# A change to a kernel

A Trainium2 kernel in raw Bass. Each change is traced through the code before it is run; then its result is given, and at the end why.

## The inputs

From the reference program:

~~~python
D_MODEL = 2048
BATCH = 1
SEQ = 1024
DEPTH = 1
DEC_BATCH = 8
DEC_SEQ = 1
PAST_LEN = 1024
PAGE_SIZE = 128
N_META = 16
POOL_WINDOWS = (2, 4, 8, 16)
N_POOL_GROUPS = len(POOL_WINDOWS)
POOL_W = D_MODEL // 2
POOL_GROUP = POOL_W // N_POOL_GROUPS
POOL_PAD = max(POOL_WINDOWS) - 1
ATTN_W = D_MODEL // 2
HEAD_DIM = 128
N_HEADS = ATTN_W // HEAD_DIM
N_KV_HEADS = 2
GQA_GROUP = N_HEADS // N_KV_HEADS
N_IDX_HEADS = 16
IDX_DIM = 64
TOPK_MAX = 256
Q_BLOCK = 128
D_MIX = POOL_W + ATTN_W
SPLIT_WIDTHS = (POOL_W, POOL_W, N_HEADS * HEAD_DIM, N_KV_HEADS * HEAD_DIM, N_KV_HEADS * HEAD_DIM,
                ATTN_W, N_IDX_HEADS * IDX_DIM, IDX_DIM, N_IDX_HEADS)
D_IN_PROJ = sum(SPLIT_WIDTHS)
RMS_EPS = 1e-6
kernel_name = 'hymba_pool_dsa_alibi_step'
_drawn_inputs = setup_inputs
def setup_inputs(seed: int = 0) -> dict:
    key = jax.random.key(seed)
    ks = jax.random.split(key, 14)
    n_pages = PAST_LEN // PAGE_SIZE
    n_used = DEC_BATCH * n_pages
    n_phys = n_used + max(1, n_used // 4)
    nrm = jax.random.normal
    page_table = jax.random.permutation(ks[0], n_phys)[:n_used].reshape(DEC_BATCH, n_pages).astype(jnp.int32)
    return {
        'x_prompt': nrm(ks[1], (BATCH, SEQ, D_MODEL), jnp.float32),
        'x_sample': nrm(ks[2], (DEC_BATCH, DEC_SEQ, D_MODEL), jnp.float32),
        'cache_k': nrm(ks[3], (DEPTH, n_phys, PAGE_SIZE, N_KV_HEADS, HEAD_DIM), jnp.float32),
        'cache_v': nrm(ks[4], (DEPTH, n_phys, PAGE_SIZE, N_KV_HEADS, HEAD_DIM), jnp.float32),
        'cache_idx_k': nrm(ks[5], (DEPTH, n_phys, PAGE_SIZE, IDX_DIM), jnp.float32),
        'state_pool': nrm(ks[6], (DEPTH, DEC_BATCH, POOL_PAD, POOL_W), jnp.float32),
        'page_table': page_table,
        'meta_tokens': nrm(ks[7], (N_META, D_MODEL), jnp.float32),
        'norm_g': 1.0 + 0.1 * nrm(ks[8], (DEPTH, D_MODEL), jnp.float32),
        'w_in': nrm(ks[9], (DEPTH, D_MODEL, D_IN_PROJ), jnp.float32) * D_MODEL ** -0.5,
        'w_pool': nrm(ks[10], (DEPTH, N_POOL_GROUPS, POOL_GROUP, POOL_GROUP), jnp.float32) * POOL_GROUP ** -0.5,
        'pool_scale': 1.0 + 0.1 * nrm(ks[11], (DEPTH, POOL_W), jnp.float32),
        'w_out': nrm(ks[12], (DEPTH, D_MIX, D_MODEL), jnp.float32) * D_MIX ** -0.5,
        'final_norm_g': 1.0 + 0.1 * nrm(ks[13], (D_MODEL,), jnp.float32),
    }
def setup_inputs(seed=0):
    import zlib
    import numpy as np
    out = dict(_drawn_inputs(seed))
    spreads = {}
    factors = {}
    for name, (base, spread) in spreads.items():
        noise = np.random.default_rng([zlib.crc32(name.encode()), seed]).standard_normal(out[name].shape)
        drawn = base * np.exp(spread * noise) if base else spread * noise
        out[name] = jnp.asarray(drawn.astype(out[name].dtype))
    for name, factor in factors.items():
        out[name] = (out[name] * factor).astype(out[name].dtype)
    return out
~~~

## The kernel

This version passes the check below. Parts that the changes do not touch are left out, as marked.

~~~python
from contextlib import ExitStack
import concourse.bass as bass
import numpy as np
from concourse import mybir
F32 = mybir.dt.float32
F32R = mybir.dt.float32r
I32 = mybir.dt.int32
ALU = mybir.AluOpType
ACT = mybir.ActivationFunctionType
AX = mybir.AxisListType
D = 2048
META, SEQ, NSAMP = 16, 1024, 8
L = META + SEQ
T = L + NSAMP
NTILE = -(-T // 128)
TAIL = L - 128 * (NTILE - 1)
POOLW, GROUP, PAD = 1024, 256, 15
HEADS, KVH, HD = 8, 2, 128
# ... lines 19 to 26 left out
KT = D // 128
HALF = KT // 2
NMAIN = C_QI // 128
NQI = IH * ID // 128
NOUT = D // 128
CHUNKS = [(0, 350), (350, 350), (700, T - 700)]
BANK = 512
# ... lines 34 to 45 left out
def keys_of(i):
    return min(128 * (i + 1), L)
# ... lines 48 to 70 left out
def build(nc, io):
# ... lines 72 to 78 left out
    def x_parts(i):
        if i == 0:
            return [(0, META, meta[:, :]), (META, 128 - META, xp[0, 0:128 - META, :])]
        lo = 128 * i - META
        if i < NTILE - 1:
            return [(0, 128, xp[0, lo:lo + 128, :])]
        return [(0, TAIL, xp[0, lo:SEQ, :]), (TAIL, NSAMP, xs_[:, 0, :])]
    X_PARTS = [len(x_parts(i)) for i in range(NTILE)]
    with ExitStack() as top:
        def sem(name):
            return top.enter_context(nc.semaphore(name))
        def sb(name, shape, dt=F32, ctx=top):
            return ctx.enter_context(nc.sbuf_tensor(name, shape, dt))
        ps = top.enter_context(nc.psum_tensor("ps", [128, 8, BANK], F32))
        psf = ps[:, :, :].rearrange("p b c -> p (b c)")
# ... lines 94 to 96 left out
        wraw = sb("wraw", [128, 4, HALF, 128])
        whi = sb("whi", [128, 2, HALF, 128], F32R)
        wlo = sb("wlo", [128, 2, HALF, 128], F32R)
        with ExitStack() as c1:
            opart = sb("opart", [128, HALF, 2, T], F32R, c1)
# ... lines 102 to 112 left out
            with ExitStack() as c2:
                oattn = sb("oattn", [128, HALF, 2, T], F32R, c2)
        with ExitStack() as c1:
            fh = sb("fh", [128, 2, 3, D], F32, c1)
# ... lines 117 to 120 left out
        with ExitStack() as c1:
# ... lines 122 to 125 left out
            khi0 = sb("khi0", [128, 2, HALF, ID + IH], F32R, c1)
            klo0 = sb("klo0", [128, 2, HALF, ID + IH], F32R, c1)
        stage = sb("stage", [128, 2, T])
        score = sb("score", [128, sum(keys_of(i) for i in TOPK_TILES)])
# ... lines 130 to 183 left out
        SOFF = {i: sum(keys_of(j) for j in TOPK_TILES if j < i) for i in TOPK_TILES}
# ... lines 185 to 193 left out
        orow1 = stage
        ring = stage[:, :, :].rearrange("p s t -> p (s t)")[:, 0:4 * BANK].rearrange("p (s c) -> p s c", c=BANK)
        def score_of(i):
            return score[:, SOFF[i]:SOFF[i] + keys_of(i)]
        S = {}
        for name in (
# ... lines 200 to 207 left out
                     "p_turned", "pt_copied", "amax", "aexp", "abias", "normed0", "normed1", "inverse", "dist_made",
# ... lines 209 to 213 left out
                     "lw_hi", "lw_lo", "o_kept", "o_mm", "oa_hi", "oa_lo", "op_hi", "op_lo", "ow_hi", "ow_lo",
# ... lines 215 to 218 left out
        block = top.enter_context(nc.Block())
        B_MAIN = 1 + NQI
        B_OUT = B_MAIN + NMAIN
# ... lines 222 to 231 left out
        def before(n):
            return max(m for m in range(n) if pair(m) == pair(n))
        def loads(n):
            return sum(pair(m) == pair(n) for m in range(n + 1))
        def load_half(q, n, s, src, width=128, add1=0, guard=True):
            p = pair(n)
            if guard:
                q.wait_ge(S["w_lo"], 2 * before(n) + s + 1 + 4 * add1)
            q.dma_start(wraw[:, 2 * p + s, :, 0:width],
                        src[s * HALF * 128:(s + 1) * HALF * 128, :].rearrange("(k p) n -> p k n", p=128)
                        ).then_inc(S[f"w_in{2 * p + s}"], 16)
        def load_block(q, n, src, width=128, i=None, guard=True):
            for s in range(2):
                load_half(q, n, s, src, width, 0 if i is None else i, guard)
        def split_hi(act, n, s, width=128, i=None, first=False):
# ... lines 247 to 252 left out
            nc.scalar.activation(hi[:, s, :, 0:width], wraw[:, 2 * p + s, :, 0:width],
                                 ACT.Copy).then_inc(S["w_hi"], 1)
# ... lines 255 to 261 left out
        def project(pe, n, width=128, i=None, first=False):
            add2, add4 = (0, 0) if i is None else (2 * i, 4 * i)
            if not first:
                pe.wait_ge(S["evac"], before(n) + 1 + add2)
            for s in range(2):
                pe.wait_ge(S["w_lo"], 2 * n + s + 1 + add4)
                for a in range(s * HALF, s * HALF + HALF):
                    last = step(n, a, width)
                last.then_inc(S["w_used"], 1)
        def step(n, a, width=128, chunks=range(len(CHUNKS))):
            s, k = divmod(a, HALF)
            hi, lo = (whi, wlo) if n else (khi0, klo0)
            for w, parts in ((hi, (ahi, alo)), (lo, (ahi,))):
                for m in parts:
                    for c in chunks:
                        t0, tn = CHUNKS[c]
                        last = nc.tensor.matmul(ps[0:width, 3 * pair(n) + c, 0:tn], w[:, s, k, 0:width],
                                                m[:, a, t0:t0 + tn],
# ... lines 280 to 290 left out
        IUNITS = [(i, h, k) for i in TOPK_TILES for h in range(2) for k in range(IH // 2)]
        QUNITS = [(i, h) for i in TOPK_TILES for h in range(2)]
        def steps_of(first, count):
            return [("step", n, a) for n in range(first, first + count) for a in range(KT)]
        def indexer_order():
            steps = steps_of(B_MAIN, NX1)
            order, early = steps[:HALF], steps[HALF:]
            done, cost = 0, [keys_of(i) + 200 for i, _, _ in IUNITS]
            for u in range(len(IUNITS)):
                order.append(("head", u))
                until = len(early) * sum(cost[:u + 1]) // sum(cost)
                order += early[done:until]
                done = until
            return order
        def samples_order():
            steps = steps_of(B_MAIN + NX1, NX - NX1)
            order, done = [], 0
            for count, what in ((8, ("turn", 0)), (2, ("logit", 0)), (3, ("turn", 1)), (2, ("logit", 1)),
                                (3, ("turn", 2)), (2, ("logit", 2)), (3, ("turn", 3)), (2, ("logit", 3)),
                                (4, ("sum", 0))):
                order += steps[done:done + count] + [what]
                done += count
            return order + steps[done:]
        def weights_at(n, a):
            return {HALF - 1: 0, KT - 1: 1}.get(a)
        def step_among(pe, n, a):
            if a == 0:
                pe.wait_ge(S["evac"], before(n) + 1)
            if a % HALF == 0:
                pe.wait_ge(S["w_lo"], 2 * n + a // HALF + 1)
            last = step(n, a)
            if a % HALF == HALF - 1:
# ... lines 323 to 338 left out
        def load_index_keys(q, j, half):
# ... lines 340 to 344 left out
            for b in range(2):
                for k, page in enumerate(page_ids(q, 2 * j + b, first, NPAGES // 2)):
                    q.dma_start(iload[:, j % 2, first + k, b, :], cik[0, bass.ds(page, 1), :, :].rearrange("o s d -> (o s) d")
                                ).then_inc(S[f"ik{half}_in{j % 2}"], 16)
        OUT_CHUNKS = [(0, 384), (384, 384), (768, T - 768)]
        PARTS = NOUT * len(OUT_CHUNKS)
# ... lines 351 to 363 left out
        def load_pages(q, src, b, i):
            for k, page in enumerate(page_ids(q, b)):
                q.dma_start(slot(i)[:, k, :], src[0, bass.ds(page, 1), :, :, :].rearrange("o s d e -> (o s) (d e)")
                            ).then_inc(S[f"page_in{i}"], 16)
        def load_keys(q, b):
            if b == 0:
                q.wait_ge(S["kv_out"], 16 * 6)
            if b == 1:
                q.wait_ge(S["abias"], 4 * KVH * 4)
            if b in (2, 3):
                q.wait_ge(S["pv_mm"], blocks_to(len(AUNITS)))
# ... lines 375 to 383 left out
        def evacuate(act, n, width=128, i=None, func=None, first=False, stored=True, scale=1.0):
# ... lines 385 to 389 left out
            f = func or ACT.Copy
            b = 3 * pair(n)
            nc.scalar.activation(stage[0:width, p, 0:700].rearrange("p (c t) -> p c t", c=2),
                                 ps[0:width, b:b + 2, 0:350], f, scale=scale)
            nc.scalar.activation(stage[0:width, p, 700:T], ps[0:width, b + 2, 0:T - 700],
                                 f, scale=scale).then_inc(S["evac"], 1)
        def store_block(act, n, dst, width=128, i=None):
            p = parity(n)
            add2 = 0 if i is None else 2 * i
            act.wait_ge(S["evac"], n + 1 + add2)
            act.dma_start(dst, stage[0:width, p, :]).then_inc(S[f"stored{p}"], 16)
        ATILES = [8, 7, 6, 5, 4, 3, 2, 1, 0]
        AUNITS = [(i, g) for i in ATILES for g in range(KVH)]
        NHEAD = 4 * len(AUNITS)
        LAG = 6
        def prob_of(u):
            return prob0 if u % 2 == 0 else prob1
        def back_blocks(k):
# ... lines 408 to 428 stand in the diff
                    order.append(waiting)
# ... lines 430 to 466 stand in the diff
            return max(uses(n) for n in range(B_OUT) if parity(n) == p)
        def out_weights(q, m, first=False):
            if not first:
                q.wait_ge(S["ow_lo"], m - 1)
            q.dma_start(wraw[:, m % 2, :, :],
                        w_out[0, 0:POOLW, 128 * m:128 * m + 128].rearrange("(k p) n -> p k n", p=128)
                        ).then_inc(S[f"w_in{m % 2}"], 16)
        def late_weights(q, j):
            if j < 2:
                q.wait_ge(S["ow_lo"], NOUT - 1 + j)
            elif j < 4:
                q.wait_ge(S["sv_used"], 3)
            else:
                q.wait_ge(S["lw_lo"], j - 3)
            n = j % NOUT
            q.dma_start(wraw[:, j % 4, :, :],
                        w_out[0, POOLW:D, 128 * n:128 * n + 128].rearrange("(k p) n -> p k n", p=128)
                        ).then_inc(S[f"w_in{j % 4}"], 16)
        def out_hi(act, m):
            act.wait_ge(S[f"w_in{m % 2}"], 16 * (loaded_blocks(0) + m // 2 + 1))
            nc.scalar.activation(whi[:, m % 2, :, :], wraw[:, m % 2, :, :], ACT.Copy).then_inc(S["ow_hi"], 1)
# ... lines 488 to 491 left out
        def late_hi(act, j):
            act.wait_ge(S[f"w_in{j % 4}"], 16 * (loaded_blocks(j % 4 // 2) + (NOUT // 2 if j % 4 < 2 else 0) + j // 4 + 1))
            if j < 2:
                act.wait_ge(S["o_mm"], 3 * (NOUT - 1 + j))
            else:
                act.wait_ge(S["l_mm"], j - 1)
            nc.scalar.activation(whi[:, j % 2, :, :], wraw[:, j % 4, :, :], ACT.Copy).then_inc(S["lw_hi"], 1)
        def late_lo(dve, j):
            dve.wait_ge(S["lw_hi"], j + 1)
            nc.vector.tensor_tensor(wlo[:, j % 2, :, :], wraw[:, j % 4, :, :], whi[:, j % 2, :, :].bitcast(F32),
                                    ALU.subtract).then_inc(S["lw_lo"], 1)
        def fill_act(act, n, c, k):
            if k < HALF - 1:
                return
            t0, tn = OUT_CHUNKS[c]
            act.wait_ge(S["o_mm"], 3 * n + c + 1)
            if c == 0 and n < 2:
# ... lines 509 to 515 stand in the diff
                else:
                    late_hi(act, n + 2 - NOUT)
                act.wait_ge(S["o_kept"], 3 * n + 3)
                act.dma_start(part_d[128 * n:128 * n + 128, :], stage[:, n % 2, :]).then_inc(S[f"stored{n % 2}"], 16)
        def fill_dve(dve, n, c, k):
            if k == HALF - 1 and c == len(OUT_CHUNKS) - 1:
                if n + 2 < NOUT:
                    out_lo(dve, n + 2)
                else:
                    late_lo(dve, n + 2 - NOUT)
        def fill_sp(sp, n, c, k):
            if c == 0 and k == 0:
                if n + 2 < NOUT:
                    out_weights(sp, n + 2)
                else:
                    late_weights(sp, n + 2 - NOUT)
        def fill_pe(pe, n, c, k):
            t0, tn = OUT_CHUNKS[c]
            if c == 0 and k == 0:
# ... lines 535 to 545 stand in the diff
        def score_bank(k, w):
            return 0 if k % 2 == 0 else 2048 - (w - 2 * BANK if w > 2 * BANK else 0)
        SAMPLE_BANKS = (0, 1, 2, 5)
        sout = skt[0:HEADS, :, :].rearrange("p a (j c) -> p (a j) c", c=BANK)
        def sample_out(b):
            return ps[0:HEADS, SAMPLE_BANKS[b // 2], 256 * (b % 2):256 * (b % 2) + 256]
        def blocks_to(u):
            return sum(i + 1 for i, _ in AUNITS[:u])
        def tiles_of(c):
            return [t for t in range(3 * c, 3 * c + 3)]
        def x_count(c):
            return sum(X_PARTS[c::3]) + sum(X_PARTS[3 * c:3 * c + 3])
        def dist_of(i):
            if i in SOFF:
                return score_of(i)
            return dist01[:, 128 * (i * (i + 1) // 2):128 * (i * (i + 1) // 2) + keys_of(i)]
        def page_ids(q, b, first=0, count=NPAGES):
            at = b * NPAGES + first
            _, ids = nc.values_load_multi_w_load_instructions(
                pages[0:1, at:at + count], engines=[q.engine], min_val=0, max_val=NPHYS - 1)
            return ids
        @block.sync
        def _(sp):
            sp.dma_start(cst[:, :], consts[:, 0:K_S]).then_inc(S["cst_in"], 16)
            sp.dma_start(pages[:, :], ptab.rearrange("(o b) k -> o (b k)", o=1)).then_inc(S["pages_in"], 16)
            for i in range(NTILE):
                if i >= 3:
                    sp.wait_ge(S["x_turned"], 4 * (i - 2))
                for r0, n, src in x_parts(i):
                    sp.dma_start(xt[r0:r0 + n, i % 3, :], src).then_inc(S[f"x_in{i % 3}"], 16)
# ... lines 576 to 672 left out
            def load_z(u):
                i, g = AUNITS[u]
# ... lines 675 to 691 left out
            def store_kv():
                sp.wait_ge(S["kvtok_kept0"], (NTILE + 1) // 2)
                sp.wait_ge(S["kvtok_kept1"], NTILE // 2)
                keys, values = io["new_k_prompt"][0, 0], io["new_v_prompt"][0, 0]
                sp.dma_start(keys[0:full].rearrange("(t p) g d -> p t (g d)", p=128), ktok[:, :, :]).then_inc(S["kv_out"], 16)
                sp.dma_start(keys[full:L].rearrange("t g d -> t (g d)"), ktail[0:TAIL, :]).then_inc(S["kv_out"], 16)
                sp.dma_start(io["new_k_sample"][0, :, 0].rearrange("b g d -> b (g d)"), ktail[TAIL:TAIL + NSAMP, :]
                             ).then_inc(S["kv_out"], 16)
                sp.dma_start(values[0:full].rearrange("(t p) g d -> p t (g d)", p=128), vtok[:, 0:NTILE - 1, :]
                             ).then_inc(S["kv_out"], 16)
                sp.dma_start(values[full:L].rearrange("t g d -> t (g d)"), vtok[0:TAIL, NTILE - 1, :]
# ... lines 703 to 705 left out
            for what, *x in prompt_order():
                if what == "operand" and x[0] + 2 < HALF:
                    load_operand(x[0] + 2)
                if what == "fill":
                    fill_sp(sp, *x)
                if what != "soft":
# ... lines 712 to 718 left out
                if v is not None:
                    i, g = AUNITS[v]
# ... lines 721 to 725 left out
                    if v + 2 < len(AUNITS):
# ... lines 727 to 729 left out
                if k == 63:
                    sp.wait_ge(S["abias"], 4 * KVH * 7)
# ... lines 732 to 736 left out
            for what, *x in sample_order():
                if what == "fill":
                    fill_sp(sp, *x)
                if what == "keys" and x[0] % (2 * KVH) == KVH and x[0] // KVH + 1 < NSAMP:
# ... lines 741 to 746 left out
            with nc.allow_non_contiguous_dma(reason="32-byte rows"):
                sp.wait_ge(S["sgated"], 1)
                sp.dma_start(mixt[POOLW:D, L:T].rearrange("(h p) t -> p h t", p=128), osamp[:, :, :]
                             ).then_inc(S["os_stored"], 16)
            sp.wait_ge(S["os_stored"], 16)
            for p in range(2):
                sp.wait_ge(S[f"o_stored{p}"], 16 * len(AUNITS[p::2]))
            for k in range(4):
                load_late_operand(k)
            for what, *x in last_order():
                if what == "fill":
                    fill_sp(sp, *x)
                if what == "operand" and x[0] + 4 < HALF:
                    load_late_operand(x[0] + 4)
            def load_part(j):
                c, n = divmod(j, NOUT)
                t0, tn = OUT_CHUNKS[c]
# ... lines 764 to 793 stand in the diff
                for q in range(4):
                    act.wait_ge(S["x_turned"], 4 * i + q + 1)
                    c = cols_of(i)
                    nc.scalar.activation(ahi[:, 4 * q:4 * q + 4, 128 * i:128 * i + c],
                                         ps[:, TBANKS[q], :].rearrange("p (k t) -> p k t", k=4)[:, :, 0:c],
                                         ACT.Copy).then_inc(S["a_hi"], 1)
            for i in range(NTILE):
                n = cols_of(i)
                act.wait_ge(S[f"x_in{i % 3}"], 16 * sum(X_PARTS[i % 3:i + 1:3]))
                if i:
                    act.wait_ge(S["x_sqrt"], i)
                nc.scalar.activation(xsq[0:n, :], xt[0:n, i % 3, :], ACT.Square,
                                     accum_out=nst[0:n, 0, i:i + 1]).then_inc(S["x_sq"], 1)
                act.wait_ge(S["x_rms"], i + 1)
                nc.scalar.activation(nst[0:n, 3, i:i + 1], nst[0:n, 2, i:i + 1], ACT.Sqrt).then_inc(S["x_sqrt"], 1)
                if i:
                    turned_hi(i - 1)
# ... lines 811 to 829 left out
            nc.scalar.activation(khi[:, :], relub[:, :], ACT.Copy).then_inc(S["ki_hi"], 1)
            def query_hi(n):
# ... lines 832 to 836 left out
                nc.scalar.activation(qst[:, n % 2, :, 0:c], qraw[:, :, 0:c], ACT.Copy).then_inc(S["q_hi"], 1)
            query_hi(0)
            act.wait_ge(S["ki_lo"], 1)
            for what, *x in indexer_order():
# ... lines 841 to 848 left out
                rows, w = rows_of(i), keys_of(i)
# ... lines 850 to 854 left out
            for what, *x in samples_order():
                if what == "step":
                    step_act(act, *x)
                if what == "turn":
# ... lines 859 to 862 left out
                    nc.scalar.activation(ikt[:, 0:PAST], psf[:, 3072:3072 + PAST], ACT.Copy).then_inc(S["ik_copied"], 1)
# ... lines 864 to 877 left out
            nc.scalar.activation(ulrow[:, :], psf[0:PAD + NSAMP, 3072:4096], ACT.Copy).then_inc(S["ul_kept"], 1)
            act.wait_ge(S["st_summed"], 1)
            nc.scalar.activation(sst[:, :, :], psf[:, 3072:3072 + 64].rearrange("p (c b) -> p c b", b=NSAMP),
                                 ACT.Copy).then_inc(S["st_kept"], 1)
# ... lines 882 to 884 left out
            def pool_group(g, i2, func, first=False, heads=None):
                for q in range(4):
# ... lines 887 to 892 left out
                    if q == 0:
# ... lines 894 to 897 left out
                        nc.scalar.activation(psg[:, :], psc[:, bass.ds(g * 2, 2)], ACT.Copy).then_inc(S["psg_kept"], 1)
# ... lines 899 to 905 left out
                for x in range(6):
                    m, c = divmod(x, 3)
                    t0, tn = CHUNKS[c]
                    act.wait_ge(S["p_mm"], g * 6 + x + 1)
                    nc.scalar.activation(pt[:, m, t0:t0 + tn], ps[:, 6 + x % 2, 0:tn], ACT.Identity,
                                         scale=psg[:, m:m + 1]).then_inc(S["p_scaled"], 1)
            groups = POOLW // GROUP
            pool_group(0, 0, ACT.Copy, first=True, heads=0)
            with act.Fori(1, 2) as g:
                pool_group(g, g * 2, ACT.Copy, heads=4)
            with act.Fori(2, groups - 1) as g:
                pool_group(g, g * 2, ACT.Copy)
            for q in range(4):
# ... lines 919 to 921 left out
                r0 = (n - B_MAIN) * 128
                store_block(act, n, proj[r0:r0 + 128, :])
# ... lines 924 to 934 left out
            for x in range(6):
                m, c = divmod(x, 3)
                t0, tn = CHUNKS[c]
                act.wait_ge(S["p_mm"], g * 6 + x + 1)
                nc.scalar.activation(pt[:, m, t0:t0 + tn], ps[:, 6 + x % 2, 0:tn], ACT.Identity,
                                     scale=psc[:, g * 2 + m:g * 2 + m + 1]).then_inc(S["p_scaled"], 1)
            for n in range(B_GRP + 4 * groups, B_OUT):
# ... lines 942 to 944 left out
                r0 = (n - B_MAIN) * 128
                store_block(act, n, proj[r0:r0 + 128, :])
# ... lines 947 to 950 left out
            nc.scalar.activation(akh[:, :, :], kin[:, :, 0:L], ACT.Copy).then_inc(S["ak_hi"], 1)
            def query_parts(s):
# ... lines 953 to 956 left out
                nc.scalar.activation(qh[:, s % 2, :, 0:c], qin[:, :, 0:c], ACT.Copy).then_inc(S["aq_hi"], 1)
            query_parts(0)
            nc.scalar.activation(knew[:, :, :], kin[:, :, L:T], ACT.Copy).then_inc(S["knew_kept"], 1)
            for i in range(0, NTILE, 2):
                n = cols_of(i)
                act.wait_ge(S["kv_turned"], i + 1)
                nc.scalar.activation(key_rows(i)[0:n, :], ps[0:n, i % 6, 0:KVH * HD], ACT.Copy)
                nc.scalar.activation(vtok[0:n, i, :], ps[0:n, i % 6, KVH * HD:2 * KVH * HD],
                                     ACT.Copy).then_inc(S["kvtok_kept0"], 1)
            out_hi(act, 0)
            out_hi(act, 1)
            def operand_hi(k):
                act.wait_ge(S[f"operand_in{k % 2}"], 16 * (k // 2 + 1))
                nc.scalar.activation(opart[:, k, 0, :], orow1[:, k % 2, :], ACT.Copy).then_inc(S["op_hi"], 1)
            for what, *x in prompt_order():
                if what == "operand":
                    operand_hi(*x)
                if what == "fill":
                    fill_act(act, *x)
                if what == "turn":
                    v, j, t = x
                    i = AUNITS[v][0]
# ... lines 979 to 983 left out
                    nc.scalar.activation(pts[0:kn, t % 2, 0:w], ps[0:kn, 6 + t % 2, 0:w], ACT.Copy
                                         ).then_inc(S["pt_copied"], 1)
                if what != "soft":
                    continue
                k = x[0]
                if k < NHEAD and k % (4 * KVH) == 4 * KVH - 3 and k // (4 * KVH) + 1 < NTILE:
                    query_parts(k // (4 * KVH) + 1)
                if 1 <= k <= NHEAD:
                    u, r = divmod(k - 1, 4)
                    n, w = rows_of(AUNITS[u][0]), keys_of(AUNITS[u][0])
                    act.wait_ge(S["amax"], k)
                    p = prob_of(u)[0:n, r, 0:w]
                    h = 4 * AUNITS[u][1] + r
                    nc.scalar.activation(p, p, ACT.Exp, bias=ast[0:n, 0, u % NPROB, r:r + 1], scale=slope(h),
                                         accum_out=ast[0:n, 1, u % NPROB, r:r + 1]).then_inc(S["aexp"], 1)
                if k % 2 and 3 <= k < NHEAD + 2:
                    u, r = divmod(k - 2, 4)
                    n, w = rows_of(AUNITS[u][0]), keys_of(AUNITS[u][0])
                    act.wait_ge(S["inverse"], (k - 1) // 2)
                    p = prob_of(u)[0:n, r, 0:w]
                    nc.scalar.activation(p, p, ACT.Copy, scale=ast[0:n, 2, u % NPROB, r:r + 1]).then_inc(S["normed1"], 1)
            for what, *x in sample_order():
                if what == "fill":
                    fill_act(act, *x)
                if what == "keys" and x[0] < NSAMP * KVH:
                    m = x[0]
                    act.wait_ge(S["sk_turned"], m + 1)
                    if m == 0:
                        act.wait_ge(S["p_turned"], blocks_to(len(AUNITS)))
                    if m >= 2:
                        act.wait_ge(S["sqk"], m - 1)
                    nc.scalar.activation(skt[:, m % 2, :], psf[:, 2048 + 1024 * (m % 2):3072 + 1024 * (m % 2)],
                                         ACT.Copy).then_inc(S["sk_copied"], 1)
                if what == "keys" and x[0] == NSAMP * KVH:
# ... lines 1018 to 1021 left out
                if what == "probs":
                    act.wait_ge(S["sp_turned"], 1)
                    for p in range(2):
                        act.wait_ge(S[f"o_stored{p}"], 16 * len(AUNITS[p::2]))
                    nc.scalar.activation(spt[:, 0:NPAGES, :], ps[:, 7, :].rearrange("p (j r) -> p j r", r=64), ACT.Copy)
                    nc.scalar.activation(spt[0:1, NPAGES, :], ps[0:1, 4, 0:64], ACT.Copy).then_inc(S["spt_copied"], 1)
                if what == "values" and x[0] % 2:
                    j = x[0] // 2
                    act.wait_ge(S["sv_used"], 2 * j + 2)
                    nc.scalar.activation(sout[:, j, :], ps[0:HEADS, SAMPLE_BANKS[j], :], ACT.Copy).then_inc(S["so_copied"], 1)
            def late_operand_hi(k):
                act.wait_ge(S["sv_used"], NSAMP)
                act.wait_ge(S[f"operand_in{k % 4}"], 16 * ((HALF // 2 if k % 4 < 2 else 0) + k // 4 + 1))
                nc.scalar.activation(oattn[:, k, 0, :], orow2[:, k % 4, :], ACT.Copy).then_inc(S["oa_hi"], 1)
            for what, *x in last_order():
                if what == "fill":
                    fill_act(act, *x)
                if what == "operand":
                    late_operand_hi(*x)
            def squares(t, c0, c1, row):
                c, n = t // 3, cols_of(t)
                done = t + (3 if c == 2 and c0 else 0)
                if done:
                    act.wait_ge(S["squared"], done)
                act.wait_ge(S["h_added"], NOUT * c + c1 // 128)
                nc.scalar.activation(sqj[0:n, c0:c1], fh[0:n, c % 2, t % 3, c0:c1], ACT.Square,
# ... lines 1048 to 1051 left out
            def store_y(i):
                act.wait_ge(S["f_done"], i + 1)
                for r0, n, _ in x_parts(i):
                    if i == 0 and r0 == 0:
                        continue
                    if i == NTILE - 1 and r0:
                        dst = io["y_sample"][:, 0, :]
                    else:
                        lo = 128 * i - META + r0
                        dst = io["y_prompt"][0, lo:lo + n, :]
                    act.dma_start(dst, fh[r0:r0 + n, i // 3 % 2, i % 3, :]).then_inc(S[f"y_out{min(i // 3, 1)}"], 16)
            EARLY_COLS = 12 * 128
            for j in range(PARTS):
                c, n = divmod(j, NOUT)
# ... lines 1066 to 1075 left out
            for t in tiles_of(2):
                squares(t, EARLY_COLS, D, 0)
            roots(2)
            for t in tiles_of(2):
# ... lines 1080 to 1083 left out
        @block.vector
        def _(dve):
# ... lines 1086 to 1091 left out
            def turned_lo(i):
                for q in range(4):
# ... lines 1094 to 1096 left out
                    nc.vector.tensor_tensor(alo[:, 4 * q:4 * q + 4, out],
                                            ps[:, TBANKS[q], :].rearrange("p (k t) -> p k t", k=4)[:, :, 0:c],
# ... lines 1099 to 1150 left out
            for what, *x in indexer_order():
# ... lines 1152 to 1164 left out
                nc.vector.scalar_tensor_tensor(out=out, in0=relu_of(u)[0:rows, 0:keys_of(i)],
# ... lines 1166 to 1175 left out
            def largest(count, tiles=TOPK_TILES):
                for m, t in enumerate(TOPK_TILES):
# ... lines 1178 to 1182 left out
                dve.wait_ge(S["maxed"], count)
            def take(count, tiles=TOPK_TILES):
                for m, t in enumerate(TOPK_TILES):
# ... lines 1186 to 1190 left out
                dve.wait_ge(S["taken"], count)
            early = 0
            for what, *x in samples_order():
                if what == "sum":
# ... lines 1195 to 1197 left out
                if what == "turn" and x[0] % 2 == 0:
# ... lines 1199 to 1213 left out
            for what, *x in samples_order():
                after = after or what == "sum"
# ... lines 1216 to 1221 left out
            blocks = B_OUT - first
            assert early + blocks == ROUNDS and blocks % 2 == 0
            with dve.Fori(0, blocks // 2) as i:
# ... lines 1225 to 1230 left out
            for t in TOPK_TILES:
# ... lines 1232 to 1234 left out
                chain(nc.vector.scalar_tensor_tensor(out=x, in0=x, scalar=cst[0:n, K_TQ + t:K_TQ + t + 1],
                                                     in1=spos[0:n, 0:keys_of(t)], op0=ALU.add, op1=ALU.add))
            for t in range(FIRST_TOPK):
                nc.vector.tensor_scalar(dist_of(t), spos[:, 0:keys_of(t)], cst[:, K_TQ + t:K_TQ + t + 1], None,
# ... lines 1239 to 1250 left out
            for i in range(1, NTILE, 2):
                n = cols_of(i)
                dve.wait_ge(S["kv_turned"], i + 1)
                nc.vector.tensor_copy(key_rows(i)[0:n, :], ps[0:n, i % 6, 0:KVH * HD])
                nc.vector.tensor_copy(vtok[0:n, i, :], ps[0:n, i % 6, KVH * HD:2 * KVH * HD]).then_inc(S["kvtok_kept1"], 1)
# ... lines 1256 to 1258 left out
            def operand_lo(k):
                dve.wait_ge(S["op_hi"], k + 1)
                nc.vector.tensor_tensor(opart[:, k, 1, :], orow1[:, k % 2, :], opart[:, k, 0, :].bitcast(F32),
                                        ALU.subtract).then_inc(S["op_lo"], 1)
            def normalize(u, r):
                i, g = AUNITS[u]
                n, w = rows_of(i), keys_of(i)
# ... lines 1266 to 1273 left out
            def gate(u):
                i, g = AUNITS[u]
# ... lines 1276 to 1282 left out
                nc.vector.tensor_tensor(osb[:, u % 2, :, 0:n],
                                        ps[:, 2, 0:4 * n].rearrange("p (h t) -> p h t", h=4),
                                        zin[:, u % 2, :, 0:n], ALU.mult).then_inc(S["gated"], 1)
            for what, *y in prompt_order():
                if what == "operand":
                    operand_lo(*y)
                if what == "fill":
                    fill_dve(dve, *y)
                if what != "soft":
                    continue
                k = y[0]
                if k < NHEAD:
                    u, r = divmod(k, 4)
                    i, g = AUNITS[u]
                    n, w = rows_of(i), keys_of(i)
# ... lines 1298 to 1303 left out
                    nc.vector.tensor_tensor_reduce(x, dist_of(i)[0:n, :], psf[0:n, o:o + w], 1.0, NEG_TAKEN, ALU.add,
                                                   ALU.max, peak).then_inc(S["abias"], 1)
                    dve.wait_ge(S["abias"], k + 1)
                    nc.vector.tensor_scalar(peak, peak, -slope(4 * g + r), None, ALU.mult).then_inc(S["amax"], 1)
                if 2 <= k < NHEAD + 2:
                    normalize(*divmod(k - 2, 4))
                if k < NHEAD and k % 8 == 6 and k // 8 + 1 < NTILE:
# ... lines 1311 to 1354 left out
            def join(j):
                t0, tn = OUT_CHUNKS[j // NOUT]
# ... lines 1357 to 1362 left out
            def add_residual(j):
# ... lines 1364 to 1366 left out
                if n == 0:
                    dve.wait_ge(S[f"x_in{c}"], 16 * x_count(c))
# ... lines 1369 to 1396 left out
            for p in range(2):
                dve.wait_ge(S[f"stored{p}"], 16 * (stored_blocks(p) + NOUT // 2))
# ... lines 1399 to 1414 left out
        def _(pe):
# ... lines 1416 to 1540 left out
            with pe.Fori(0, POOLW // GROUP) as g:
# ... lines 1542 to 1545 left out
                for x in range(6):
                    m, c = divmod(x, 3)
                    t0, tn = CHUNKS[c]
# ... lines 1549 to 1561 left out
            for i in range(NTILE):
# ... lines 1563 to 1569 left out
                for b in range(2 * KVH):
                    at = slice(128 * i, 128 * i + n)
                    src = kin[:, b, at] if b < KVH else vin[:, b - KVH, at] if i < NTILE - 1 else vtail[:, b - KVH, :]
# ... lines 1573 to 1578 left out
            def scores(k):
# ... lines 1580 to 1584 left out
                if k >= 2:
                    pe.wait_ge(S["abias"], k - 1)
# ... lines 1587 to 1594 left out
            def turn(v, j, t):
# ... lines 1596 to 1606 left out
            def weigh(v, j, t):
# ... lines 1608 to 1613 left out
                if j == 0 and v == 0:
                    pe.wait_ge(S["abias"], 7)
# ... lines 1616 to 1626 left out
            pe.wait_ge(S["abias"], NHEAD)
            pe.wait_ge(S["pt_copied"], blocks_to(len(AUNITS)))
            def sample_scores(m):
                if m < NSAMP * KVH:
# ... lines 1631 to 1633 left out
                    if m == 1:
                        pe.wait_ge(S["gated"], len(AUNITS))
# ... lines 1636 to 1658 left out
            def turn_probs():
# ... lines 1660 to 1662 left out
                nc.tensor.transpose(ps[0:1, 4, 0:64], sprob[:, PAST:PAST + 1], ident[0:64, 0:64]).then_inc(S["sp_turned"], 1)
# ... lines 1664 to 1706 left out
            for j in range(PARTS):
                t0, tn = OUT_CHUNKS[j // NOUT]
# ... lines 1709 to 1722 left out
        def _(pool):
# ... lines 1724 to 1728 left out
            for i in range(NTILE):
                n = cols_of(i)
                pool.wait_ge(S[f"x_in{i % 3}"], 16 * sum(X_PARTS[i % 3:i + 1:3]))
# ... lines 1732 to 1756 left out
            for g in range(POOLW // GROUP):
# ... lines 1758 to 1760 left out
                for c in range(2):
                    u = pu[:, c, :]
                    a, b = pt[:, 0, :], pt[:, 1, :]
                    src, dst, step = u, a, 1
                    while step < w:
                        nc.gpsimd.tensor_copy(dst[:, 0:step], src[:, 0:step])
                        chain(nc.gpsimd.tensor_tensor(dst[:, step:L], src[:, step:L], src[:, 0:L - step], ALU.add))
                        src, dst, step = dst, (b if dst is a else a), 2 * step
# ... lines 1769 to 1798 left out
def kernel(**inputs):
# ... lines 1800 to 1804 left out
    io = {n: nc.dram_tensor(n, a.shape, mybir.dt.from_np(a.dtype), kind="ExternalInput").ap()
          for n, a in arrays.items()}
    for n, shape in _OUTS:
        io[n] = nc.dram_tensor(n, shape, F32, kind="ExternalOutput").ap()
# ... lines 1809 to 1811 left out
~~~

## The check

Each version is built for the chip and then run in the instruction-level simulator with its race detector on. The run must end, and the outputs must be finite and agree with the reference within bounds. A version can fail by a data race, a semaphore race, a deadlock, NaN or inf, wrong values, a read of memory that it has not written, or a refusal by the build. The simulator fills memory that was never written with NaN and refuses most reads of bytes that still belong to an earlier tile. The race detector takes semaphore waits and drains, with what follows from them, as order. Queue order serves between TensorE's matmuls and transposes, except in the row-tile case below; on another engine it does not order a compute instruction's write after an earlier compute instruction's read, whatever the distance. It also counts as data races, when nothing orders them, two engines on one PSUM bank and 32-partition quadrant, reads included; two matmuls from different row tiles of one tiling mode into one bank and quadrant; and two Pool instructions in which different Q7 cores both read or both write the same 16 partitions, the cores being counted from each operand's start partition. A wait on an engine's compute instruction covers its earlier compute instructions. Most reads of SBUF or PSUM bytes last written under another tensor's name are refused, padding included.

## Change 1, to the kernel above

~~~diff
--- before.py
+++ after.py
@@ -408,21 +408,20 @@
             if k < LAG:
                 return []
             v, r = divmod(k - LAG, 4)
-            if v >= len(AUNITS) or r == 3:
+            if v >= len(AUNITS) or r >= 2:
                 return []
             i = AUNITS[v][0]
-            return [(v, j) for j in range(r * (i + 1) // 3, (r + 1) * (i + 1) // 3)]
+            return [(v, j) for j in range(r * (i + 1) // 2, (r + 1) * (i + 1) // 2)]
         def gated_at(k):
             v, r = divmod(k - LAG - 4, 4)
             return v if r == 0 and 0 <= v < len(AUNITS) else None
         LAST_K = NHEAD + LAG + 1
-        FILLS = [("fill", n, c, k) for n in range(NOUT) for c in range(len(OUT_CHUNKS)) for k in range(HALF)]
-        IN_PROMPT, IN_SAMPLES = 216, 96
+        FILLS = [[("fill", n, c, k) for k in range(HALF)] for n in range(NOUT) for c in range(len(OUT_CHUNKS))]
+        IN_PROMPT, IN_SAMPLES = 27, 12
         def prompt_order():
-            fills = FILLS[:IN_PROMPT]
-            first = 8
-            cost = [0 if k < first else 350 + (keys_of(AUNITS[k // 4][0]) if k < NHEAD else 100) for k in range(LAST_K)]
-            order, waiting, done, t = [], None, 0, 0
+            free = [k for k in range(HALF + 1, LAST_K) if not back_blocks(k)]
+            cost = [350 + (keys_of(AUNITS[k // 4][0]) if k < NHEAD else 100) for k in free]
+            order, waiting, done, t = [], None, 1, 0
             for k in range(LAST_K):
                 order.append(("score", k))
                 if waiting:
@@ -430,37 +429,45 @@
                     waiting = None
                 if k < HALF:
                     order.append(("operand", k))
-                until = len(fills) * sum(cost[:k + 1]) // sum(cost)
                 blocks = back_blocks(k)
-                here, share = fills[done:until], max(1, len(blocks))
-                done = until
-                for x in range(share):
-                    if x < len(blocks):
-                        order.append(("turn", *blocks[x], t))
+                if not blocks:
+                    order.append(("soft", k))
+                for x, block in enumerate(blocks):
+                    order.append(("turn", *block, t))
                     if x == 0:
                         order.append(("soft", k))
-                    order += here[x * len(here) // share:(x + 1) * len(here) // share]
-                    if x < len(blocks):
-                        if waiting:
-                            order.append(waiting)
-                        waiting = ("weigh", *blocks[x], t)
-                        t += 1
-            assert not waiting
+                    if waiting:
+                        order.append(waiting)
+                    waiting = ("weigh", *block, t)
+                    t += 1
+                if 1 <= k <= HALF:
+                    order.append(FILLS[0][k - 1])
+                if k in free:
+                    until = 1 + (IN_PROMPT - 1) * sum(cost[:free.index(k) + 1]) // sum(cost)
+                    for chunk in FILLS[done:until]:
+                        order += chunk
+                    done = until
+            assert not waiting and done == IN_PROMPT
             return order
         def sample_order():
-            fills = FILLS[IN_PROMPT:IN_PROMPT + IN_SAMPLES]
-            order, done = [], 0
-            for count, what in ([(3, ("keys", m)) for m in range(NSAMP * KVH + 1)] + [(17, ("probs", 0)), (4, ("copied", 0))]
-                                + [(3, ("values", b)) for b in range(NSAMP)]):
-                order += fills[done:done + count] + [what]
-                done += count
-            return order + fills[done:]
+            before = ([("keys", m) for m in (1, 4, 7, 10, 13, 16)] + [("probs", 0)] * 3 + [("copied", 0)]
+                      + [("values", b) for b in (3, 6)])
+            order, done = [], IN_PROMPT
+            for what in ([("keys", m) for m in range(NSAMP * KVH + 1)] + [("probs", 0), ("copied", 0)]
+                         + [("values", b) for b in range(NSAMP)]):
+                for _ in range(before.count(what)):
+                    order += FILLS[done]
+                    done += 1
+                order.append(what)
+            assert done == IN_PROMPT + IN_SAMPLES
+            return order
         def last_order():
-            fills = FILLS[IN_PROMPT + IN_SAMPLES:]
             order = []
-            for k in range(HALF):
-                order += [("operand", k)] + fills[k * len(fills) // HALF:(k + 1) * len(fills) // HALF]
+            for k, chunk in enumerate(FILLS[IN_PROMPT + IN_SAMPLES:]):
+                order += ([("operand", k)] if k < HALF else []) + chunk
             return order
+        def fill_bank(q):
+            return 7 if q >= IN_PROMPT + IN_SAMPLES and q % 2 else 3
         def loaded_blocks(p):
             return sum(pair(n) == p for n in range(B_OUT))
         def stored_blocks(p):
@@ -509,7 +516,8 @@
                 act.wait_ge(S["op_lo"], HALF)
             if c == 0 and n >= 2:
                 act.wait_ge(S[f"stored{n % 2}"], 16 * (stored_blocks(n % 2) + n // 2))
-            nc.scalar.activation(stage[:, n % 2, t0:t0 + tn], ps[:, 3, 0:tn], ACT.Copy).then_inc(S["o_kept"], 1)
+            nc.scalar.activation(stage[:, n % 2, t0:t0 + tn], ps[:, fill_bank(3 * n + c), 0:tn],
+                                 ACT.Copy).then_inc(S["o_kept"], 1)
             if c == len(OUT_CHUNKS) - 1:
                 if n + 2 < NOUT:
                     out_hi(act, n + 2)
@@ -535,11 +543,11 @@
                 pe.wait_ge(S["ow_lo"], n + 1)
             if n == 0 and c == 0:
                 pe.wait_ge(S["op_lo"], k + 1)
-                pe.wait_ge(S["abias"], 8)
             elif k == 0:
-                pe.wait_ge(S["o_kept"], 3 * n + c)
+                q = 3 * n + c
+                pe.wait_ge(S["o_kept"], q - (q > IN_PROMPT + IN_SAMPLES))
             for w, x in ((whi, 0), (whi, 1), (wlo, 0)):
-                last = nc.tensor.matmul(ps[:, 3, 0:tn], w[:, n % 2, k, :], opart[:, k, x, t0:t0 + tn],
+                last = nc.tensor.matmul(ps[:, fill_bank(3 * n + c), 0:tn], w[:, n % 2, k, :], opart[:, k, x, t0:t0 + tn],
                                         start=k == 0 and w is whi and x == 0, stop=k == HALF - 1 and w is wlo)
             if k == HALF - 1:
                 last.then_inc(S["o_mm"], 1)
@@ -764,30 +772,32 @@
                 if j >= 4:
                     sp.wait_ge(S["l_kept"], j - 3)
                 sp.dma_start(part[:, j % 4, 0:tn], part_d[128 * n:128 * n + 128, t0:t0 + tn]).then_inc(S[f"part_in{j % 4}"], 16)
-            def load_x(c):
-                for t in tiles_of(c):
-                    for r0, n, src in x_parts(t):
-                        sp.dma_start(fh[r0:r0 + n, c % 2, t - 3 * c, :], src).then_inc(S[f"x_in{c}"], 16)
+            def load_x(c, t):
+                for r0, n, src in x_parts(3 * c + t):
+                    sp.dma_start(fh[r0:r0 + n, c % 2, t, :], src).then_inc(S[f"x_in{c}"], 16)
             late_weights(sp, 2)
             late_weights(sp, 3)
             sp.wait_ge(S["o_mm"], PARTS)
             for p in range(2):
                 sp.wait_ge(S[f"stored{p}"], 16 * (stored_blocks(p) + NOUT // 2))
             load_part(0)
+            for t in range(3):
+                load_x(0, t)
             load_part(1)
-            load_x(0)
             load_part(2)
             load_part(3)
             for j in range(PARTS):
                 if j + 4 < PARTS:
                     late_weights(sp, j + 4)
                     load_part(j + 4)
-                if j == 1:
-                    load_x(1)
+                if j in (5, 7, 9):
+                    load_x(1, (j - 5) // 2)
+                if j == 11:
                     sp.dma_start(fg[:, :], fin_g.partition_broadcast(128)).then_inc(S["fg_in"], 16)
                 if j == NOUT + 10:
                     sp.wait_ge(S["y_out0"], 16 * 3)
-                    load_x(2)
+                if NOUT + 10 <= j < NOUT + 13:
+                    load_x(2, j - NOUT - 10)
         @block.scalar
         def _(act):
             def turned_hi(i):
~~~

### Trace

1. The hunks in order.
 - `back_blocks`: each attention unit's turn/weigh blocks fall in two rounds (r = 0, 1) instead of three.
 - `FILLS`: now a list of 48 chunks of HALF = 8 steps. `IN_PROMPT`, `IN_SAMPLES` are 27 and 12 chunks.
 - `prompt_order`: chunk 0 is spread over k = 1..8, one step per k. Chunks 1..26 go whole into `free` values of k. `first = 8` is gone.
 - `sample_order` and `last_order`: whole chunks between events.
 - `fill_bank`: bank 3, or bank 7 for odd q >= 39. It is used by the copy in `fill_act` and the matmul in `fill_pe`.
 - `fill_pe`: `pe.wait_ge(S["abias"], 8)` is removed and the `o_kept` wait is relaxed for q > 39.
 - SP tail: the `load_x` loads are split per tile and spread over j.

2. Counts. NOUT = 16 and there are three `OUT_CHUNKS`, so there are 48 chunks. 27 + 12 leaves 9 for `last_order`, where k = 0..8 and `k < HALF` emits the eight operands. The `before` list has 6 + 3 + 1 + 2 = 12 entries, matching `IN_SAMPLES`. Old 216 and 96 steps equal 27 × 8 and 12 × 8. The orders are complete.

3. `back_blocks`. For unit v the blocks sit at k = 6 + 4v and 7 + 4v. For tile 8, r = 0 gives range(0, 4) and r = 1 gives range(4, 9). For tile 0, r = 0 gives range(0, 0) and r = 1 gives range(0, 1). All blocks appear once.
 The question is whether a turn reads probabilities too early. Head 3 of v is normalized at soft k = 4v + 5, one k before. The probability buffer is reused at unit v + 2, from k = 4v + 8, after the turns in order. The last block is at k = 75 with `LAST_K` = 79, so `assert not waiting` holds. `gated_at` fires at 4v + 10, after the last weigh. Closed as far as order goes.

4. Chunk 0 and bank 3. In the new code chunk 0's step kk = k - 1 is issued on TensorE at the end of iteration k, for k = 1..8. Each step writes `ps[:, fill_bank(0), 0:tn]`, which is bank 3, columns 0..383, on all 128 partitions.
 Who else uses bank 3 then? `score_bank(k, w)` returns, for odd k, `2048 - (w - 2 * BANK if w > 2 * BANK else 0)`. `ATILES` begins with 8, so units 0 and 1 (heads k = 0..7) are tile 8, where `keys_of(8)` = min(1152, 1040) = 1040. Odd k therefore gives 2048 - 16 = 2032. Bank 3 spans 1536..2047, so the scores of k = 1, 3, 5, 7 occupy its columns 496..511, plus banks 4 and 5.
 Tile 7 has w = 1024 and starts at 2048, outside bank 3. So bank 3 becomes free of scores after k = 7, which is `abias` 8. That is exactly the removed wait, and the old `first = 8` also kept fills out of those iterations.
 The even side confirms the arithmetic: k = 0, 2, 4, 6 spill 16 columns into bank 2, and the printed weigh guard is `pe.wait_ge(S["abias"], 7)`, the end of k = 6.

5. Does some remaining wait order the fill against the score read? The reader is on VectorE: `nc.vector.tensor_tensor_reduce(x, dist_of(i)[0:n, :], psf[0:n, o:o + w], ...).then_inc(S["abias"], 1)`. The assignment of o is among the lines left out, but `score_bank` is the printed placement, and both guards of step 4 fit it.
 - Iteration 1: TensorE issues score 1 (bank 3 tail), then fill kk = 0, which waits `S["op_lo"]` >= 1 and `ow_lo` >= 1. VectorE runs `operand_lo(0)`, soft 0, `operand_lo(1)`, soft 1. `op_lo` 1 comes from `operand_lo(0)`, before soft 1 reads bank 3. Nothing makes fill kk = 0 wait for that read, nor the read wait for the fill.
 - Iteration 2: score 2 waits `abias` >= 1, covering soft 0 only. Fill kk = 1 waits `op_lo` >= 2, which is `operand_lo(1)`, still before soft 1. Again unordered.
 - Iteration 3: score 3 waits `abias` >= 2, so soft 1 is done by then; fill kk = 2 waits `op_lo` >= 3, from `operand_lo(2)`. Soft 3 reads the bank 3 tail of score 3 and is unordered against fills kk = 2 and kk = 3.
 - Iteration 8: score 8 waits `abias` >= 7, covering soft 6, while fill kk = 7 waits `op_lo` 8 from `operand_lo(7)`, before soft 7. These two waits alone do not order it after soft 7.
 So TensorE writes bank 3 in all four quadrants while VectorE may read bank 3 of the same partitions. Disjoint columns do not help: the Trainium skill's PSUM page states that TensorE writing and VectorE reading one bank × quadrant collide whatever the address. The check counts this as a data race.

6. A second effect on the same bank. Chunk 0 is one accumulation group open from k = 1 to k = 8 (`start=k == 0 and ...`). Scores 3, 5 and 7 write bank 3 in the middle. If their first matmul carries the start flag (its lines are left out), the PSUM page says it clears the written-bits of the whole 2 KiB bank, so the next fill step overwrites the partial sum. On a chip the result would be wrong sums for output block 0, columns 0..383. This fault would come after the race.

7. Bank 7 in the last phase. q = 39 is the first user and waits `o_kept` >= 39. Chunk 38's copy stands before `("values", 6)`, after `probs`, on ScalarE, so that wait covers the earlier `spt` copy from bank 7 and the `pts` copies. q = 40 (bank 3) waits 39 and q = 41 (bank 7) waits 40, which is the copy of q = 39. Every reuse waits for the chunk two before. Closed for the printed users; the banks of the final PARTS matmuls are left out.

8. Weights. `fill_sp` for n at c = 0, k = 0 loads n + 2 under `ow_lo` >= n + 1, and `out_hi(n + 2)` follows `o_mm` 3n + 3. Whole chunks keep this sequence, and no cycle appears in the printed waits. At iteration 8 ScalarE runs soft 8 before waiting for `o_mm` 1, so no inversion shows.

9. SP tail. `load_x(1, t)` goes out at j = 5, 7, 9 into `fh[:, 1]`, and `load_x(2, t)` at j = 26, 27, 28, with `y_out0` waited at j = 26 before the first. The totals per `x_in` semaphore are unchanged, matching `x_count`. Closed.

10. Weighing. The first fault met is the pair of step 5: fill kk = 0 or kk = 1 in bank 3 against the soft 1 read of the tail of score 1, with no semaphore path after `abias` 8 was dropped. It lies in the waits themselves, hence on every schedule, and is reported while running. The possible lost partial sum of step 6 comes later. The forecast is a data race on PSUM bank 3.

Verdict before the run: it fails with a data race (chance of passing: 6 in 100).

### Result

The version failed with a data race.

~~~text
PsumBankConflict: PSUM bank conflict (core 0): DVE READ(ps) and the earlier PE WRITE(ps) both use PSUM bank 3, partitions 0-31, and nothing orders them: the earlier instruction is PE instruction #7217 and engine DVE is only synchronized with PE instructions through #7214.
Prior Instruction I-10249 :  PE Matmult out=[dt.float32@ps_set+1536:[[4096, 128], [1, 384]]] in=[dt.float32r@opart_set:[[16768, 128], [1, 384]], dt.float32r@wlo_set:[[2048, 128], [1, 128]]] start_tensor_calc=False stop_tensor_calc=False tile_size=(128, 128) tile_position=(0, 0) 
Current Instruction I-4947 : DVE TENSOR_TENSOR_REDUCE_ADD_MAX wait:S[aqk]>=2 out=[dt.float32@prob0_set+1040:[[4160, 16], [1, 1040]], dt.float32@ast_set+1:[[24, 16], [1, 1]]] in=[dt.float32@score_set+4224:[[5264, 16], [1, 1040]], dt.float32@ps_set+2032:[[4096, 16], [1, 1040]], -300000000000000000000000000000000000000, 1] isa_opcode=174 verify=True op_name=TENSOR_TENSOR_REDUCE_ADD_MAX rd1_en=True subdim=0 shape=CustomDveShape.TTSS imm2=0.0 row=1 perf_max=0 stateful=False 
~~~

## Trying a fix

Step 5 found it: `ps_set+2032` with `S[aqk]>=2` is soft 1's score read, and PE #7217, `ps_set+1536` with 384 columns and `wlo`, is fill step 0. DVE is synchronized only through #7214. A repair must move chunk 0 after score 7 and restore `abias` 8 together; restoring the wait alone would deadlock.

~~~diff
--- before.py
+++ after.py
@@ -441,6 +441,6 @@
                     waiting = ("weigh", *block, t)
                     t += 1
-                if 1 <= k <= HALF:
-                    order.append(FILLS[0][k - 1])
+                if k == HALF:
+                    order += FILLS[0]
                 if k in free:
                     until = 1 + (IN_PROMPT - 1) * sum(cost[:free.index(k) + 1]) // sum(cost)
@@ -544,4 +544,5 @@
             if n == 0 and c == 0:
                 pe.wait_ge(S["op_lo"], k + 1)
+                pe.wait_ge(S["abias"], 8)
             elif k == 0:
                 q = 3 * n + c
~~~

All scores reaching bank 3 are issued before chunk 0, and `abias` 8 covers their last read. This also removes the interrupted accumulation group of step 6. At k = 8, soft 7 needs only score 7, already issued, so the wait can be met; all 48 chunks remain and `done` still starts at 1. The remaining risk is a hidden conflict on bank 7 with the final matmuls, whose banks are left out, or another left-out wait tied to the old order. Chance of passing: 85 in 100.

The patched version passed the check.

The pass confirms that moving chunk 0 to k = 8 and restoring the wait cures the race in the simulator; it was not run on a chip. "A repair must" do both is too strong: at k = 9, `scores(9)` already waits `abias` 8. "Needs only score 7" omits VectorE's earlier `amax` and `normalize` work. The spread of chunk 0 over k = 1..8 is given up. Bank 7 passed; the banks of the final matmuls remain unseen.

## Why change 1 failed

The deciding rule is the check's and the PSUM page's: TensorE and VectorE may not be on one bank and quadrant together, even at disjoint columns. Before the change, `first = 8` and `pe.wait_ge(S["abias"], 8)` protected these lines. A chip can be harmed too: the page gives `PSUM_COLLISION`, status 1004 and wrong read data when the accesses coincide.

The trace in hindsight. Steps 4 and 5 decided it. The message confirms the offset 2032, whose use step 5 inferred from `score_bank` because the assignment of `o` is left out; it names one of the two pairs in step 10.

Step 6's second fault was not run alone and rests on unseen start flags. With 16 score rows it would touch partitions 0-31 only. The patched version does not have it, since chunk 0 runs whole at k = 8, after the last score that reaches bank 3. The pass, in the simulator, leaves no reported fault in steps 7 to 9, whose hunks the patch keeps.

To carry over. When accumulation steps are moved earlier and a wait goes with them, compute every tile's offset into that PSUM bank, spill columns included, and check that the remaining waits order those steps against every other engine's access to the quadrants of the bank that they write.
